# A change to a kernel

A Trainium2 kernel in raw Bass. Each change is traced through the code before it is run; then its result is given, and at the end why.

## The inputs

From the reference program:

~~~python
D_MODEL = 1024
BATCH = 1
SEQ = 256
DEPTH = 1
DEC_BATCH = 8
DEC_SEQ = 4
PAST_LEN = 2048
PAGE_SIZE = 128
D_RNN = D_MODEL
N_GATE_BLOCKS = 8
GATE_BLOCK = D_RNN // N_GATE_BLOCKS
CONV_A_WIDTH = 4
RG_C = 8.0
D_CONF = D_MODEL
CONF_WIDTH = 31
N_EXPERTS = 32
TOP_K = 4
D_EXPERT = D_MODEL
SWIGLU_LIMIT = 7.0
SWIGLU_ALPHA = 1.702
EPS = 1e-6
D_IN = D_RNN + 2 * D_CONF + 2 * D_MODEL
kernel_name = 'hawk_conformer_moe_parallel_step'
_drawn_inputs = setup_inputs
def setup_inputs(seed: int = 0) -> dict:
    key = jax.random.key(seed)
    ks = jax.random.split(key, 40)
    f32 = jnp.float32
    nrm = lambda k, shape, s: jax.random.normal(k, shape, f32) * s
    L = DEPTH
    lam_u = jax.random.uniform(ks[10], (L, D_RNN), f32, minval=0.9, maxval=0.999)
    lam_s = lam_u ** (1.0 / RG_C)
    return {
        'x_prompt': nrm(ks[0], (BATCH, SEQ, D_MODEL), 1.0),
        'x_sample': nrm(ks[1], (DEC_BATCH, DEC_SEQ, D_MODEL), 1.0),
        'state_conv_a': nrm(ks[2], (L, DEC_BATCH, CONV_A_WIDTH - 1, D_RNN), 1.0),
        'state_h': nrm(ks[3], (L, DEC_BATCH, D_RNN), 0.5),
        'state_conf': nrm(ks[4], (L, DEC_BATCH, CONF_WIDTH - 1, D_CONF), 0.5),
        'g_mix': 1.0 + nrm(ks[5], (L, D_MODEL), 0.02),
        'w_in': nrm(ks[6], (L, D_MODEL, D_IN), D_MODEL ** -0.5),
        'w_conv_a': nrm(ks[7], (L, CONV_A_WIDTH, D_RNN), CONV_A_WIDTH ** -0.5),
        'b_conv_a': nrm(ks[8], (L, D_RNN), 0.02),
        'w_rg_a': nrm(ks[9], (L, N_GATE_BLOCKS, GATE_BLOCK, GATE_BLOCK), GATE_BLOCK ** -0.5),
        'b_rg_a': nrm(ks[11], (L, D_RNN), 0.02),
        'w_rg_x': nrm(ks[12], (L, N_GATE_BLOCKS, GATE_BLOCK, GATE_BLOCK), GATE_BLOCK ** -0.5),
        'b_rg_x': nrm(ks[13], (L, D_RNN), 0.02),
        'rg_lambda': jnp.log(lam_s) - jnp.log1p(-lam_s),
        'w_conf_dw': nrm(ks[14], (L, CONF_WIDTH, D_CONF), CONF_WIDTH ** -0.5),
        'b_conf_dw': nrm(ks[15], (L, D_CONF), 0.02),
        'g_conf_ln': 1.0 + nrm(ks[16], (L, D_CONF), 0.02),
        'b_conf_ln': nrm(ks[17], (L, D_CONF), 0.02),
        'w_conf_pw': nrm(ks[18], (L, D_CONF, D_MODEL), D_CONF ** -0.5),
        'b_conf_pw': nrm(ks[19], (L, D_MODEL), 0.02),
        'w_out': nrm(ks[20], (L, D_MODEL, D_MODEL), D_MODEL ** -0.5),
        'g_ffn': 1.0 + nrm(ks[21], (L, D_MODEL), 0.02),
        'w_router': nrm(ks[22], (L, D_MODEL, N_EXPERTS), D_MODEL ** -0.5),
        'b_router': nrm(ks[23], (L, N_EXPERTS), 0.01),
        'w_gate': nrm(ks[24], (L, N_EXPERTS, D_MODEL, D_EXPERT), D_MODEL ** -0.5),
        'b_gate': nrm(ks[25], (L, N_EXPERTS, D_EXPERT), 0.02),
        'w_up': nrm(ks[26], (L, N_EXPERTS, D_MODEL, D_EXPERT), D_MODEL ** -0.5),
        'b_up': nrm(ks[27], (L, N_EXPERTS, D_EXPERT), 0.02),
        'w_down': nrm(ks[28], (L, N_EXPERTS, D_EXPERT, D_MODEL), D_EXPERT ** -0.5),
        'b_down': nrm(ks[29], (L, N_EXPERTS, D_MODEL), 0.02),
        'g_final': 1.0 + nrm(ks[30], (D_MODEL,), 0.02),
    }
def setup_inputs(seed=0):
    import zlib
    import numpy as np
    out = dict(_drawn_inputs(seed))
    spreads = {}
    factors = {'b_rg_a': 12.833,
     'b_conf_ln': 3.131,
     'b_router': 3.109,
     'b_gate': 6.605,
     'b_up': 8.0,
     'b_down': 6.285,
     'g_final': 21.28,
     'b_rg_x': 5.056}
    for name, (base, spread) in spreads.items():
        noise = np.random.default_rng([zlib.crc32(name.encode()), seed]).standard_normal(out[name].shape)
        drawn = base * np.exp(spread * noise) if base else spread * noise
        out[name] = __import__('jax').numpy.asarray(drawn.astype(out[name].dtype))
    for name, factor in factors.items():
        out[name] = (out[name] * factor).astype(out[name].dtype)
    return out
~~~

## The kernel

This version passes the check below. Parts that the changes do not touch are left out, as marked.

~~~python
from contextlib import ExitStack
import numpy as np
import concourse.bass as bass
from concourse import mybir
from concourse.alu_op_type import AluOpType as ALU
ACT = mybir.ActivationFunctionType
F32 = mybir.dt.float32
BF16 = mybir.dt.bfloat16
I32 = mybir.dt.int32
AX_X = mybir.AxisListType.X
P = 128
D = 1024
NT = D // P
T_P = 256
SEQS, STEPS = 8, 4
T_S = SEQS * STEPS
T = T_P + T_S
TILES = 3
T_PAD = TILES * P
KA, KC = 4, 31
HA, HC = KA - 1, KC - 1
E = 32
CAP = 64
# ... lines 24 to 28 left out
SLOTS = 6
KQ = NT // 2
SLOT = 4096
MIX_CHUNKS = 14
EARLY = 8
AHEAD = 5
TILE_ORDER = (2, 0, 1)
BK_GU, BK_D, BK_X, BK_SEL, BK_HT, BK_OUT = 0, 2, 3, 4, 5, 6
BANKS = 7
# ... lines 38 to 62 left out
JOBS = mixer_jobs()
JOB = {name: j for j, (name, _) in enumerate(JOBS)}
def emptied_before(j, who):
    return sum(w == who for _, w in JOBS[:j + 1])
def build(nc, A, O):
    with ExitStack() as ctx:
        def sb(name, shape, dt=F32):
            return ctx.enter_context(nc.sbuf_tensor(name, shape, dt))
        def sem(name):
            return ctx.enter_context(nc.semaphore(name))
        ring = sb("ring", [P, SLOTS, SLOT])
        acc = sb("acc", [P, TILES, D])
        par = sb("par", [P, NT, N_PAR])
        w_rg = sb("w_rg", [P, 2, NT, P])
        w_rt = sb("w_rt", [P, NT, E])
# ... lines 78 to 81 left out
        ones = sb("ones", [P, P])
# ... lines 83 to 85 left out
        st_rows = sb("st_rows", [P, D])
        tri = sb("tri", [P, P], BF16)
        tri_s = sb("tri_s", [P, P], BF16)
        ones_h = sb("ones_h", [P, P], BF16)
        h0 = sb("h0", [P, NT, SEQS])
# ... lines 91 to 97 stand in the diff
        rank = sb("rank", [P, TILES, E])
# ... lines 99 to 105 stand in the diff
            at[0] += words
            assert at[0] <= WS, at
            return ws[:, at[0] - words:at[0]]
# ... lines 109 to 143 left out
        new_cols = ig_w[:, D:D + NT * N_NEW].rearrange("p (c t) -> p c t", c=NT)
        silu = [vx_w[:, TW + c * T:TW + (c + 1) * T] for c in range(NT - 1)] + [sg_w[:, T:2 * T]]
        v_sum = xc_w[:, 2 * T_S * KC:2 * T_S * KC + T]
        v_sq = silu[0:NT - 1] + [sg_w[:, 0:T]]
# ... lines 148 to 160 stand in the diff
        h_rest = hid_t_w[:, 0:D]
        y_e = take(D)
        first_gu = ws[:, at[0]:at[0] + SLOT]
        g_e = take(512)
# ... lines 165 to 167 left out
        take(SLOT - 4 * 512)
        sel = take(2 * TILES * CAP // 2).bitcast(BF16).rearrange("p (i b s) -> p i b s", b=2, i=TILES)
        sel_w_w = take(TILES * 2 * CAP)
        sel_w = sel_w_w.rearrange("p (i d s) -> p i d s", i=TILES, d=2)
# ... lines 172 to 183 stand in the diff
        conv_ps = ps[:, BANKS, :].rearrange("p (n t) -> p n t", n=2)
        inv_ps = ps[:, BANKS, 0:T]
        s_x = [sem(f"x{i}_loaded") for i in range(TILES)]
# ... lines 187 to 190 left out
        s_gain = sem("g_mix_loaded")
        s_rt = sem("router_and_g_ffn_loaded")
        s_bias = [sem(f"{n}_bias_loaded") for n in ("gate", "up", "down")]
# ... lines 194 to 200 stand in the diff
        s_wrg = sem("gate_blocks_loaded")
        landed = [sem(f"slot{s}_landed") for s in range(SLOTS)]
        used = sem("chunks_used")
        filled = sem("psum_filled")
        empt_a = sem("psum_emptied_by_scalar")
        empt_v = sem("psum_emptied_by_vector")
# ... lines 207 to 211 left out
        s_sq = sem("squares_summed")
# ... lines 213 to 242 left out
        s_low = sem("h_low_parts_ready")
# ... lines 244 to 249 left out
        s_slotg = sem("slot_gains_ready")
# ... lines 251 to 273 left out
        s_sc = sem("output_spread_to_tokens")
# ... lines 275 to 289 left out
        w_gate = A["w_gate"][0].rearrange("e (q p k) n -> e q p (k n)", q=2, k=KQ)
        w_up = A["w_up"][0].rearrange("e (q p k) n -> e q p (k n)", q=2, k=KQ)
        w_down = A["w_down"][0].rearrange("e (q p k) n -> e q p (k n)", q=2, k=KQ)
        HALF = SLOT // 2
# ... lines 294 to 297 left out
        def w_in_cols(n, h):
            if n < 4:
                return D + h * D + n * 256
            return [0, 0, 3 * D, 3 * D, 4 * D, 4 * D][n - 4] + (n % 2) * 512 + h * 256
# ... lines 302 to 311 stand in the diff
            return (MIX_CHUNKS + m) % SLOTS
        def landed_by(m0, e=0):
            n = MIX_CHUNKS + m0
# ... lines 315 to 321 stand in the diff
        CONV_MID = 2 * (KC // 2) + 4
        N_STORES, N_ST = 16 * 3, 16 * (SEQS + 3)
# ... lines 324 to 327 left out
        def more_pieces(eng, most, piece, before=None, after=None):
# ... lines 329 to 341 left out
        with nc.Block() as block:
            @block.sync
            def _(sp):
                for i in range(2):
                    sp.dma_start(acc[:, i, :], A["x_prompt"][0, i * P:(i + 1) * P, :]).then_inc(s_x[i], 16)
                for n in range(MIX_CHUNKS):
                    if n == 2:
                        sp.dma_start(sta_rows[0:SEQS * HA, :], flat(A["state_conv_a"][0])).then_inc(s_sta, 16)
                        sp.dma_start(sta_rows[SEQS * HA:SEQS * KA, :], A["state_h"][0]).then_inc(s_sta, 16)
                        sp.dma_start(stc_rows[0:SEQS * HC // 2],
                                     flat(A["state_conf"][0]).rearrange("(h p) d -> p h d", h=2)).then_inc(s_stc, 16)
                    if n == 4:
                        for m, name in enumerate(("w_rg_a", "w_rg_x")):
                            sp.dma_start(w_rg[:, m], A[name][0].rearrange("n c d -> c n d")).then_inc(s_wrg, 16)
                        sp.dma_start(w_rt[:].rearrange("p (q k) e -> p q k e", q=2),
                                     A["w_router"][0].rearrange("(q p k) e -> p q k e", q=2, k=KQ)).then_inc(s_rt, 16)
                        sp.dma_start(b_rt[:], A["b_router"].to_broadcast([P, E])).then_inc(s_rt, 16)
                        sp.dma_start(g_ffn[:].rearrange("p (q k) -> p q k", q=2),
                                     A["g_ffn"][0].rearrange("(q p k) -> p q k", q=2, k=KQ)).then_inc(s_rt, 16)
                    if n >= SLOTS:
                        sp.wait_ge(filled, JOB[LAST_FILL[n - SLOTS]] + 1)
                    for h in range(2):
                        if n < 10:
                            c = w_in_cols(n, h)
                            dst = slot_half(n, h).rearrange("p (k n) -> p k n", k=NT)
                            sp.dma_start(dst, w_in[:, :, c:c + 256]).then_inc(s_va if n + h == 0 else landed[n % SLOTS], 16)
                        elif n < 12:
                            k = 4 * (n - 10) + 2 * h
                            dst = slot_half(n, h).rearrange("p (k n) -> p k n", k=2)
                            sp.dma_start(dst, w_pw[:, k:k + 2, :]).then_inc(landed[n % SLOTS], 16)
                        else:
                            dst = slot_half(n, h).rearrange("p (k n) -> p k n", k=4)
# ... lines 374 to 387 stand in the diff
                    load(e, m, slot_of(m), "gu", q)
                load_gu(0, 1)
                def load_early(k):
                    sp.dma_start(early_down[k], w_down[EARLY, k // KQ, :, k % KQ * D:(k % KQ + 1) * D]).then_inc(s_early, 16)
                sp.wait_ge(empt_a, EA("st1"))
                sp.dma_start(flat(O[4][0]), st_rows[0:HC, :]).then_inc(s_st, 16)
                for s in range(SEQS):
                    sp.dma_start(O[7][0][s, HC - STEPS:, :], st_rows[R_VS + s * STEPS:R_VS + (s + 1) * STEPS, :]).then_inc(s_st, 16)
                sp.dma_start(flat(O[2][0]), st_rows[R_XP:R_XS, :]).then_inc(s_st, 16)
                sp.dma_start(flat(O[5][0]), st_rows[R_XS:N_NEW, :]).then_inc(s_st, 16)
                sp.wait_ge(filled, JOB["i7"] + 1)
# ... lines 399 to 403 left out
                sp.wait_ge(filled, JOB["gb7"] + 1)
                sp.wait_ge(s_hs, 1)
                for h in range(2):
                    sp.dma_start(spare[:, h * HALF:(h + 1) * HALF],
                                 w_down[EARLY, 1, :, h * HALF:(h + 1) * HALF]).then_inc(s_early, 16)
                load_gu(0, 3)
                load_gu(1, 0)
                sp.wait_ge(filled, JOB["ho1"] + 1)
# ... lines 412 to 424 stand in the diff
                most = longest(sp)
# ... lines 426 to 432 stand in the diff
                        load(e, gu_chunk(e, q), slot_of(gu_chunk(EARLY + 2, q)), "gu", q)
                    for q in range(2):
                        load(e - 1, d_chunk(e - 1, q), slot_of(d_chunk(EARLY + 1, q)), "d", q)
                w_last = A["w_down"][0][E - 1].rearrange("(q p k) n -> q p k n", q=2, k=KQ)
                for c in range(2):
                    m = d_chunk(E - 1, c)
                    sp.wait_ge(used, m - SLOTS + 1)
                    for q in range(2):
                        here = (s_right, s_last)[q] if c else s_left
                        sp.dma_start(slot_half(MIX_CHUNKS + m, q).rearrange("p (k n) -> p k n", k=KQ),
                                     w_last[q, :, :, c * 512:(c + 1) * 512]).then_inc(here, 16)
# ... lines 444 to 453 left out
            def _(pool):
                pool.memset(ident[:], 0.0).then_inc(s_seed, 1)
                pool.memset(tri[:], 1.0).then_inc(s_seed, 1)
                pool.memset(ones[:], 1.0 / D).then_inc(s_const, 1)
# ... lines 458 to 523 left out
                pool.dma_start(O[7][0][:, 0:HC - STEPS, :], A["state_conf"][0][:, STEPS:HC, :]).then_inc(s_store, 16)
# ... lines 525 to 540 left out
                    if c > 1:
                        pool.wait_ge(s_vsq, c - 1)
                    pool.tensor_tensor(v_sq[0], v_sq[0], v_sq[c], ALU.add).then_inc(s_vsq, 1)
# ... lines 544 to 551 stand in the diff
                act.dma_start(acc[0:T_S, 2, :], flat(A["x_sample"])).then_inc(s_x[2], 16)
                act.dma_start(g_mix[:], A["g_mix"][0].rearrange("(p k) -> p k", k=NT)).then_inc(s_gain, 16)
                act.wait_ge(s_const, 1)
                act.activation(stat[:, 8 * TILES - 1:], ones[:, 0:1], ACT.Sqrt)
                def empty(name):
                    act.wait_ge(filled, JOB[name] + 1)
                    return bank(JOB[name])
                def square(i, dst, sums):
                    act.activation(dst, acc[:, i, :], ACT.Square, accum_out=stat[:, sums + i:sums + i + 1]).then_inc(s_sq, 1)
# ... lines 561 to 564 left out
                for i in range(TILES):
# ... lines 566 to 568 left out
                    if i:
                        act.wait_ge(s_sq, i)
# ... lines 571 to 574 left out
                for c in range(NT):
# ... lines 576 to 583 left out
                    if c == 0:
                        act.wait_ge(s_lam, 1)
                        act.activation(lamw[:, 1, :], lamw[:, 0, :], ACT.Exp, scale=-1.0).then_inc(s_lexp, 1)
# ... lines 587 to 630 left out
                for h in range(2):
                    act.copy(st_rows[0:N_NEW, h * 512:(h + 1) * 512], empty(f"st{h}")[0:N_NEW, :]).then_inc(empt_a, 1)
# ... lines 633 to 641 left out
                for h in range(2):
                    for c in range(4 * h, 4 * h + 4):
                        act.activation(aa[:, c, :], rt[:, c, :], ACT.Exp, scale=lamw[:, 4, c:c + 1]).then_inc(ord_a, 1)
                    act.wait_ge(ord_a, 4 * h + 4)
                    for c in range(4 * h, 4 * h + 4):
                        act.activation(rt[:, c, :], rt[:, c, :], ACT.Tanh, scale=lamw[:, 5, c:c + 1]).then_inc(s_aw, 1)
# ... lines 648 to 654 left out
                def h_part(n, i, s):
                    rows = P if i < 2 else (3 - s) * T_S
# ... lines 657 to 660 left out
                    else:
                        act.wait_ge(s_rest, n + 1)
                        ins = act.copy(part, h_rest[0:rows, :])
                    ins.then_inc(s_split, 1)
                for n, i in enumerate((2, 0)):
                    if i == 2:
# ... lines 667 to 680 stand in the diff
                    act.wait_ge(s_rawr, c + 1)
                    act.copy(h_split[:, 1, 1, half(c)], h_rest[:, half(c)]).then_inc(s_raw, 1)
                act.wait_ge(empt_v, EV("out10"))
# ... lines 684 to 686 left out
                act.wait_ge(empt_v, EV("out11"))
                raw_high(1)
                square_half(1, 13).then_inc(s_sq, 1)
                act.wait_ge(s_ms, 2 * TILES)
                act.activation(stat[:, 19:20], stat[:, 16:17], ACT.Sqrt, scale=1.0 / D).then_inc(s_root, 1)
                raw_mid(1)
                act.wait_ge(s_hn, TILES)
                act.activation(inv_b[:, 0, :], ones_h[:], ACT.Copy, scale=stat[:, 22:23]).then_inc(s_invb, 1)
                act.wait_ge(s_invb, 1)
                act.activation(inv_r, inv_b[:, 0, :], ACT.Identity, bias=stat[:, 22:23], scale=-1.0).then_inc(s_invb, 1)
# ... lines 697 to 699 left out
                act.activation(inv_b[:, 2, :], inv_b[:, 1, :], ACT.Identity, bias=inv_r[:, 0:1], scale=-1.0).then_inc(s_invb, 1)
                for n, i in enumerate(TILE_ORDER):
                    act.wait_ge(s_neg, n + 1)
                    act.activation(comb[:, i, :], lg[:, i, 0:E], ACT.Exp, bias=stat[:, i:i + 1]).then_inc(s_exp, 1)
# ... lines 704 to 706 left out
                def turned(k, b):
                    act.wait_ge(s_htp, k + 1)
                    act.copy(hid_t[:, b], ps[:, BK_HT, :].rearrange("p (k q s) -> p k q s", k=KQ, q=2)).then_inc(s_hts, 1)
                def sigmoid(k):
# ... lines 711 to 713 left out
                    act.activation(sig_e, g_e, ACT.Sigmoid, scale=ALPHA).then_inc(s_sig, 1)
                def selection(g):
                    act.wait_ge(s_stp, g + 1)
                    act.copy(sel_t, ps[:, BK_SEL, 0:T_PAD]).then_inc(s_sts, 1)
                def output(k, d, last_chunk, bk=BK_D):
                    if type(k) is int and k == EARLY:
                        act.wait_ge(s_dearly, 1)
                    else:
                        act.wait_ge(used, last_chunk + 1)
# ... lines 723 to 730 left out
                def expert(e, b, pair):
                    if b == 0:
                        selection(pair - 1)
                    turned(e - 1, 1 - b)
                    sigmoid(e)
                    if type(e) is not int or e < E - 1:
                        output(e - 1, 1 - b, d_chunk(e - 1, 1))
                most = longest(act)
                for e in range(2, EARLY + 2):
                    expert(e, e % 2, e // 2)
                with act.Fori(EARLY // 2 + 1, E // 2 - 1) as pair:
# ... lines 742 to 747 stand in the diff
                output(E - 2, 0, d_chunk(E - 2, 1))
                def last_output(c, halves, done):
                    act.wait_ge(used, d_chunk(E - 1, c) + 1)
                    for h in halves:
                        ins = act.copy(y_e[CAP:2 * CAP, c * 512 + h * 256:c * 512 + (h + 1) * 256],
# ... lines 753 to 762 left out
                def last_square(i, c):
# ... lines 764 to 767 left out
                    at = (12, 0)[c] + i
                    ins = act.activation(h_tok[:, i, c * 512:(c + 1) * 512], acc[:, i, c * 512:(c + 1) * 512], ACT.Square,
                                         accum_out=stat[:, at:at + 1])
                    if c == 1:
                        ins.then_inc(s_sq, 1)
                def last_root(i):
                    act.wait_ge(s_ms, 2 * TILES + i + 1)
                    act.activation(stat[:, 6 + i:7 + i], stat[:, 3 + i:4 + i], ACT.Sqrt, scale=1.0 / D).then_inc(s_root, 1)
# ... lines 776 to 791 left out
            def _(pe):
                def fill(name):
# ... lines 794 to 837 left out
                def turn_states():
# ... lines 839 to 844 left out
                    rows = SEQS * HC // 2
                    for i in range(4):
                        z = fill(f"stc{i}")
                        for c in range(2):
                            for h in range(2):
                                src = stc_rows[0:rows, h, (2 * i + c) * P:(2 * i + c + 1) * P]
# ... lines 851 to 899 left out
                for c in range(NT):
# ... lines 901 to 904 left out
                    ins.then_inc(filled, 1)
                pe.wait_ge(s_hs, 1)
                for h in range(2):
# ... lines 908 to 910 left out
                    ins.then_inc(filled, 1)
                for n in (12, 13):
                    pe.wait_ge(landed[n % SLOTS], mix_landed(n))
# ... lines 914 to 916 left out
                def out_rows(i, halves=(0, 1)):
                    for h in halves:
# ... lines 919 to 922 left out
                        ins.then_inc(filled, 1)
# ... lines 924 to 926 left out
                def turn_h(i, h, ready):
                    pe.wait_ge(*ready)
                    z = fill(f"ht{i}{'ab'[h]}")
                    for k in range(4):
                        ins = turn(z[:, k * P:(k + 1) * P], acc[:, i, cols(4 * h + k)])
                    ins.then_inc(filled, 1)
# ... lines 933 to 939 stand in the diff
                    z = fill(f"logits{i}")
                    for h in range(2):
                        ins = logits_half(i, h, z)
                    ins.then_inc(filled, 1)
# ... lines 944 to 949 left out
                ins.then_inc(filled, 1)
# ... lines 951 to 959 left out
                ins.then_inc(filled, 1)
# ... lines 961 to 971 left out
                ins.then_inc(filled, 1)
# ... lines 973 to 981 left out
                for i in range(TILES + 1):
                    for j in range(min(i + 1, TILES)):
                        rows = P if j < 2 else T_S
# ... lines 985 to 1016 left out
                def gather_pair(e, half):
                    if half == 0:
                        pe.wait_ge(s_sel, e)
                        if type(e) is int and e == 2:
                            pe.wait_ge(s_split, 2 * TILES)
                            pe.wait_ge(s_low, TILES)
                            pe.wait_ge(s_zrow, 1)
                    pe.wait_ge(s_xe, e + half)
                    gather_half(BK_X, half)
                def gate_up_bias(k, b, m, bk=BK_GU):
                    if m == 0:
                        pe.wait_ge(s_pick, k + 1)
                    if not (type(k) is int and k < 2):
                        pe.wait_ge((s_gc, s_uc)[m], k)
# ... lines 1031 to 1046 stand in the diff
                    for q in range(4):
                        if q == 2:
                            gate_up_bias(k, b, 1)
                        gate_up_chunk(b, q, slots[q], fills[q])
# ... lines 1051 to 1080 left out
                def down_rows(b, k0, rows, bk=BK_D):
                    for k, w in enumerate(rows, k0):
                        for h in range(2):
# ... lines 1084 to 1093 stand in the diff
                        if gathered is not None:
                            gather_pair(gathered, q)
                        if q == 0:
# ... lines 1097 to 1103 stand in the diff
                    if i == 0:
                        pe.wait_ge(s_y, k + 1)
                        pe.wait_ge(s_sts, g + 1)
                    if bk is None:
                        bk = BK_OUT
# ... lines 1109 to 1114 left out
                    else:
                        for c in range(4):
                            ins = nc.tensor.matmul(ps[c * T_S:(c + 1) * T_S, bk, 0:256], sel_t[:, 2 * P:T],
                                                   y_e[:, c * 256:(c + 1) * 256], start=True, stop=True)
                    ins.then_inc(s_sc, 1)
                def slots_from(m0, n):
# ... lines 1121 to 1126 stand in the diff
                keep_warm(ps[:, BK_X, :], 4)
                pe.wait_ge(s_selp, 1)
                pe.wait_ge(s_invb, 4)
                slot_factors(inv_ps[:, 0:2 * CAP])
                pe.wait_ge(s_split, 2 * (TILES - 1))
                pe.wait_ge(s_low, TILES - 1)
# ... lines 1133 to 1135 left out
                gather_half(BK_X, 1)
                gather_half(BK_SEL, 0)
                pe.wait_ge(empt_v, EV("rank"))
                slots, fills = slots_from(0, 7), fills_from(0, 7)
# ... lines 1140 to 1164 stand in the diff
                            (lambda: hidden_ready(e - 1)) if b else None)
                    if b == 0:
                        hidden_ready(e - 1)
                        turn_selection(e - 1, pair - 1)
                    turn_hidden(e - 1)
                    if type(e) is not int or e < E - 1:
                        if type(e) is int and e - 1 == EARLY:
                            gather_pair(e + 1, 0)
                            down_bias(EARLY, 1 - b)
                            pe.wait_ge(s_early, 96)
                            down_rows(1 - b, 0, early_down[0:4])
                            gather_pair(e + 1, 1)
                            down_rows(1 - b, 4, early_down[4:]).then_inc(s_dearly, 1)
                        else:
                            down(e - 1, 1 - b, *ring_place(d_chunk, e - 1, 2, since), gathered=e + 1 if b else None)
                most = longest(pe)
                for e in range(2, EARLY + 2):
                    expert(e, e % 2, e // 2)
# ... lines 1183 to 1189 stand in the diff
                down_chunk(0, 0, slots[0], fills[0])
                hidden_ready(E - 1)
                turn_selection(E - 1, E // 2 - 1)
                turn_hidden(E - 1)
                down_chunk(0, 1, slots[1], fills[1])
                slots, fills = ring_place(d_chunk, E - 1, 2, None)
# ... lines 1196 to 1203 left out
                def last_bias(c):
                    for h in range(2):
                        at = c * 512 + h * 256
                        nc.tensor.matmul(ps[h * CAP:(h + 1) * CAP, last_ps[c], 0:256], pick[:, 1, 1, :],
                                         bias[:, 2, at:at + 256], start=True, stop=False)
                def last_spread(i, c):
                    n = min(P, T - i * P)
                    ins = nc.tensor.matmul(ps[0:n, OUT_BANKS[i] + c, :], sel_t[:, i * P:i * P + n],
                                           y_e[:, c * 512:(c + 1) * 512], start=True, stop=True)
                    ins.then_inc((s_sca, s_sc)[c], 1)
                pe.wait_ge(s_hts, E)
                pe.wait_ge(s_pickd, E)
                pe.wait_ge(s_xe, E)
                last_bias(0)
                pe.wait_ge(s_left, 32)
                for q in range(2):
                    ins = last_down(0, q)
                ins.then_inc(used, 1)
                pe.wait_ge(s_y, E - 1)
# ... lines 1223 to 1226 left out
                last_down(1, 1).then_inc(used, 1)
# ... lines 1228 to 1253 left out
            def _(dve):
# ... lines 1255 to 1324 left out
                with dve.Fori(0, NT // 2) as half:
# ... lines 1326 to 1328 left out
                    for j in range(KC):
                        past = 0
                        if j == KC // 2:
# ... lines 1332 to 1339 left out
                            past = 4
                        elif j > KC // 2:
                            past = 4
# ... lines 1343 to 1391 left out
                first = slice(T_P, T, STEPS)
# ... lines 1393 to 1399 left out
                for c in range(NT):
                    V.scalar_tensor_tensor(mt[:, c, :], full(f"pw{c}")[:, 0:T], par[:, c, B_PW:B_PW + 1], gate_b[:, c, :],
                                           ALU.add, ALU.mult).then_inc(empt_v, 1)
                    dve.wait_ge(empt_v, EV(f"pw{c}"))
                    V.tensor_tensor(mt[:, c, :], mt[:, c, :], gate_a[:, c, :], ALU.add).then_inc(s_m, 1)
                dve.wait_ge(s_m, NT)
                V.memset(h_rows[3 * T_S:, :], 0.0).then_inc(s_zrow, 1)
                def complete(i, halves=(0, 1)):
                    if i == 2:
# ... lines 1409 to 1412 left out
                        ins.then_inc(empt_v, 1)
                        return
                    for h in halves:
                        a = acc[:, i, h * 512:(h + 1) * 512]
                        V.tensor_tensor(a, full(f"out{i}{h}"), a, ALU.add).then_inc(empt_v, 1)
                def repeat_samples():
                    dve.wait_ge(empt_v, EV("out2"))
# ... lines 1420 to 1422 left out
                def h_factor(n, i):
                    dve.wait_ge(s_root, TILES + n + 2)
# ... lines 1425 to 1431 stand in the diff
                def rest(n, i):
                    dve.wait_ge(s_split, 2 * n + 1)
                    if 0 < n:
                        dve.wait_ge(s_low, n)
                    if n == TILES - 1:
                        dve.wait_ge(s_rawl, 2)
                    rows = h_rows_of(i, 1)[0]
# ... lines 1439 to 1441 left out
                def low(n, i):
                    dve.wait_ge(s_split, 2 * n + 2)
                    rows, part = h_rows_of(i, 2)
                    mid = h_split[:, 1, i, :] if i < 2 else h_rows[0:rows, :]
                    V.tensor_tensor(part, h_rest[0:rows, :], mid, ALU.subtract).then_inc(s_low, 1)
                def choose(n, i):
                    dve.wait_ge(s_hn, n + 1)
                    V.scalar_tensor_tensor(lg[:, i, 0:E], full(f"logits{i}")[:, 0:E], stat[:, 21 + i:22 + i], b_rt[:], ALU.mult,
                                           ALU.add).then_inc(empt_v, 1)
                    dve.wait_ge(empt_v, EV(f"logits{i}"))
# ... lines 1452 to 1454 left out
                    V.tensor_scalar(mask_h[:, i, :], lgr[:, i, 0:E], 3.0e38, None, ALU.is_equal).then_inc(s_mask, 1)
                    V.tensor_scalar(stat[:, i:i + 1], top[:, i, 0:1], -1.0, None, ALU.mult).then_inc(s_neg, 1)
# ... lines 1457 to 1461 left out
                def half(c):
                    return slice(c * 512, (c + 1) * 512)
# ... lines 1464 to 1535 left out
                def pair_ps(m, k):
                    bk = BK_OUT if type(k) is int and k == 1 else BK_GU
# ... lines 1538 to 1611 left out
                def expert(e, b, pair):
                    adds = b == 1 and not (type(pair) is int and pair == 0)
                    if adds:
                        add_tile(pair - 1, 0)
                    clamp_gate(e, gu_chunk(e, 1))
                    if adds:
                        add_tile(pair - 1, 1)
                        add_tile(pair - 1, 2)
                    clamp_up(e, gu_chunk(e, 3))
                    if b == 1:
                        take_pair(e + 1, 0)
                    hidden(e)
                    if type(e) is not int or e < E - 2:
                        pick_gate_up(e + 2, b)
                        if b == 0:
                            for n in range(2):
                                select(e + (2 + n), n, rank)
                    select_weighted(e, b, pair, rank)
                    if b == 1:
                        take_pair(e + 1, 1)
# ... lines 1632 to 1656 left out
                def last_mean(i):
                    dve.wait_ge(s_sq, 2 * TILES + i + 1)
                    V.tensor_scalar(stat[:, 3 + i:4 + i], stat[:, i:i + 1], stat[:, 12 + i:13 + i], D * EPS, ALU.add,
                                    ALU.add).then_inc(s_ms, 1)
                dve.wait_ge(used, d_chunk(E - 1, 1) + 1)
                V.tensor_copy(y_e[CAP:2 * CAP, 768:1024], ps[CAP:2 * CAP, BK_D, 0:256]).then_inc(s_yb, 1)
# ... lines 1663 to 1670 left out
                def next_ranks(r):
                    dve.wait_ge(s_cnt, r)
                    V.tensor_scalar(rnk2[:, :, :], rnk2[:, :, :], -float(CAP), None, ALU.add).then_inc(s_cnt, 1)
# ... lines 1674 to 1687 left out
                def norm_again():
                    dve.wait_ge(s_fin, TILES)
                    V.memset(stat[:, 12:13], 0.0).then_inc(s_sum, 1)
# ... lines 1691 to 1697 stand in the diff
                norm_rows(2, 2 * TILES + 3)
                more_pieces(dve, most, piece, next_ranks, norm_again)
# ... lines 1700 to 1718 left out
~~~

## The check

Each version is built for the chip and then run in the instruction-level simulator with its race detector on. The run must end, and the outputs must be finite and agree with the reference within bounds. A version can fail by a data race, a semaphore race, a deadlock, NaN or inf, wrong values, a read of memory that it has not written, or a refusal by the build. The simulator fills memory that was never written with NaN and refuses most reads of bytes that still belong to an earlier tile. The race detector takes semaphore waits and drains, with what follows from them, as order. Queue order serves between TensorE's matmuls and transposes, except in the row-tile case below; on another engine it does not order a compute instruction's write after an earlier compute instruction's read, whatever the distance. It also counts as data races, when nothing orders them, two engines on one PSUM bank and 32-partition quadrant, reads included; two matmuls from different row tiles of one tiling mode into one bank and quadrant; and two Pool instructions in which different Q7 cores both read or both write the same 16 partitions, the cores being counted from each operand's start partition. A wait on an engine's compute instruction covers its earlier compute instructions. Most reads of SBUF or PSUM bytes last written under another tensor's name are refused, padding included.

## Change 1, to the kernel above

~~~diff
--- before.py
+++ after.py
@@ -91,7 +91,6 @@
         stat = sb("stat", [P, 8 * TILES])
         lamw = sb("lamw", [P, 6, NT])
         lg = sb("lg", [P, TILES, E + 4])
-        lgr = sb("lgr", [P, TILES, E + 4])
         top = sb("top", [P, TILES, 8])
         mask_h = sb("mask_h", [P, TILES, E], BF16)
         comb = sb("comb", [P, TILES, E])
@@ -99,7 +98,7 @@
         rnk2 = sb("rnk2", [P, TILES, E])
         counts = sb("counts", [P, E + 1], I32)
         cntf = sb("cntf", [P, E + 1])
-        WS = 21504
+        WS = 22144
         ws = sb("ws", [P, WS])
         at = [0]
         def take(words):
@@ -148,13 +147,14 @@
         at[0] = 0
         h_tok = take(SLOT)[:, 0:TILES * D].rearrange("p (i d) -> p i d", i=TILES)
         h_cm_w = take(NT * T_PAD)
-        h_cm = h_cm_w.rearrange("p (k t) -> p k t", k=NT)
+        h_cm = h_cm_w.rearrange("p (i k t) -> p i k t", i=TILES, k=NT)
         spare = ws[:, 0:SLOT]
         g_fin = ws[:, SLOT:SLOT + D]
         w_rg_w = w_rg[:].rearrange("p m c n -> p (m c n)")
         h_split = take(3 * 2 * D // 2).bitcast(BF16).rearrange("p (s i d) -> p s i d", s=3, i=2)
         h_rows = take(D // 2).bitcast(BF16)
-        x_e = take(2 * NT * CAP).rearrange("p (k b s) -> p k b s", b=2, k=NT)
+        x_e_w = take(2 * NT * CAP)
+        x_e = x_e_w.rearrange("p (k b s) -> p k b s", b=2, k=NT)
         hid_t_w = take(2 * NT * CAP)
         hid_t = hid_t_w.rearrange("p (b k q s) -> p b k q s", b=2, k=KQ, q=2)
         st_h = hid_t_w[:, 0:D]
@@ -172,12 +172,14 @@
         inv_b = sel_w_w[:, 0:3 * P // 2].bitcast(BF16).rearrange("p (s t) -> p s t", s=3)
         inv_r = sel_w_w[:, 3 * P // 2:3 * P // 2 + P]
         sel_t = take(T_PAD)
+        lgr = sel_t[:, 0:TILES * (E + 4)].rearrange("p (i e) -> p i e", i=TILES)
         pick = take(2 * 2 * CAP // 2).bitcast(BF16).rearrange("p (b m s) -> p b m s", b=2, m=2)
-        early_down = [w_rg_w[:, 0:D], w_rg_w[:, D:2 * D], ws[:, SLOT + D:SLOT + 2 * D], st_rows[:, :]]
+        early_down = [w_rg_w[:, 0:D], w_rg_w[:, D:2 * D], h_cm_w[:, 0:D], st_rows[:, :]]
         early_down += [spare[:, k * D:(k + 1) * D] for k in range(4)]
-        assert at[0] <= WS - 2 * D
-        ahead = ws[:, WS - 2 * D:WS]
-        ahead_rows = [ahead[:, 0:D], ahead[:, D:2 * D], ws[:, SLOT + 2 * D:SLOT + 3 * D]]
+        assert at[0] <= WS - 3 * D
+        ahead = ws[:, WS - 3 * D:WS]
+        ahead_rows = [ahead[:, 0:D], ahead[:, D:2 * D], ahead[:, 2 * D:3 * D], h_cm_w[:, 2 * D:3 * D]]
+        first_down_rows = [h_cm_w[:, D:2 * D], y_e]
         ps = ctx.enter_context(nc.psum_tensor("ps", [P, 8, 512], F32))
         def bank(j):
             return ps[:, j % BANKS, :]
@@ -194,7 +196,11 @@
         s_part = sem("bias_parts_steps")
         s_btab = sem("bias_tables_ready")
         s_zrow = sem("spare_rows_cleared")
-        s_gfin = sem("g_final_loaded")
+        s_gfin = sem("g_final_row_loaded")
+        s_gps = sem("g_final_half_spread")
+        s_gsb = sem("g_final_half_in_sbuf")
+        s_fdr = sem("last_rows_of_first_down_loaded")
+        s_half = sem("first_half_of_early_chunks_used")
         s_early = sem("early_down_rows_loaded")
         s_ahead = sem("rows_of_one_down_chunk_loaded_ahead")
         s_first = sem("first_chunk_loaded")
@@ -302,10 +308,14 @@
         def later(e, n):
             return 2 if type(e) is not int or e > n else 0
         def gu_chunk(e, q):
-            return 6 * e - 3 + q - later(e, EARLY + 1)
+            return 6 * e - 3 + q - later(e, EARLY + 1) - (type(e) is not int or e > AHEAD + 1)
         def d_chunk(e, q):
-            return 6 * e + 7 + q - later(e, EARLY) - (4 if type(e) is int and e == E - 1 else 0)
+            past = type(e) is not int or e > AHEAD or (e, q) == (AHEAD, 1)
+            return 6 * e + 7 + q - later(e, EARLY) - past - (4 if type(e) is int and e == E - 1 else 0)
         N_CHUNKS = d_chunk(E - 1, 1) + 1
+        SHORT = d_chunk(0, 1)
+        BY_HALVES = range(SLOTS, 2 * SLOTS - 1)
+        HALVED = [m for m in BY_HALVES if m != SHORT]
         def mix_landed(n):
             return 32 * (n // SLOTS + 1) - (16 if n % SLOTS == 0 else 0)
         def slot_of(m):
@@ -315,7 +325,8 @@
             in_mixer = (MIX_CHUNKS - 1 - n % SLOTS) // SLOTS + 1
             held = 16 if n % SLOTS == 0 else 0
             apart = 16 if type(m0) is int and m0 >= N_CHUNKS and slot_of(m0) in (slot_of(N_CHUNKS - 2), slot_of(N_CHUNKS - 1)) else 0
-            return 32 * in_mixer + 16 * (n // SLOTS + 1 - in_mixer) + 16 * e - held - apart
+            halved = 16 * sum(m <= m0 and slot_of(m) == slot_of(m0) for m in HALVED)
+            return 32 * in_mixer + 16 * (n // SLOTS + 1 - in_mixer) + 16 * e - held - apart + halved
         LAST_FILL = ["vb1", "vb3", "vb5", "vb7", "xa3", "xa7", "ga3", "ga7", "gb3", "gb7", "pw7", "pw7", "out10", "out11"]
         EA = lambda name: emptied_before(JOB[name], "a")
         EV = lambda name: emptied_before(JOB[name], "v")
@@ -374,14 +385,19 @@
                             cols = slice((n - 12) * 512, (n - 11) * 512)
                             sp.dma_start(dst, w_out[:, 4 * h:4 * h + 4, cols]).then_inc(landed[n % SLOTS], 16)
                 def load(e, m, slot, kind, q):
+                    src = (w_gate, w_up)[q // 2][e, q % 2] if kind == "gu" else w_down[e, q]
+                    if type(m) is int and m in BY_HALVES:
+                        sp.wait_ge(s_half, m - SLOTS + 1)
+                        sp.dma_start(ring[:, slot, 0:HALF], src[:, 0:HALF]).then_inc(landed[slot], 16)
+                        if m == SHORT:
+                            return
+                        sp.wait_ge(used, m - SLOTS + 1)
+                        sp.dma_start(ring[:, slot, HALF:], src[:, HALF:]).then_inc(landed[slot], 16)
+                        return
                     if type(m) is int and m < SLOTS:
                         sp.wait_ge(filled, JOB[LAST_FILL[MIX_CHUNKS - SLOTS + m]] + 1)
                     else:
                         sp.wait_ge(used, m - SLOTS + 1)
-                    if kind == "d" and type(e) is int and (e, q) == (AHEAD, 0):
-                        sp.dma_start(ring[:, slot, 3 * D:4 * D], w_down[e, q, :, 3 * D:4 * D]).then_inc(landed[slot], 16)
-                        return
-                    src = (w_gate, w_up)[q // 2][e, q % 2] if kind == "gu" else w_down[e, q]
                     sp.dma_start(ring[:, slot, :], src).then_inc(landed[slot], 16)
                 def load_gu(e, q):
                     m = q - 1 if e == 0 else gu_chunk(e, q)
@@ -412,13 +428,17 @@
                 sp.wait_ge(s_m, NT)
                 for h in range(2):
                     sp.dma_start(first_gu[:, h * HALF:(h + 1) * HALF], w_gate[0, 0, :, h * HALF:(h + 1) * HALF]).then_inc(s_first, 16)
+                sp.dma_start(first_down_rows[1], w_down[0, 1, :, 3 * D:4 * D]).then_inc(s_fdr, 16)
+                sp.wait_ge(filled, JOB["logits2"] + 1)
+                sp.dma_start(ahead_rows[3], w_down[AHEAD, 0, :, 3 * D:4 * D]).then_inc(s_ahead, 16)
                 load_gu(1, 1)
+                sp.wait_ge(filled, JOB["logits0"] + 1)
+                load_early(2)
                 sp.wait_ge(filled, JOB["out11"] + 1)
                 load_gu(1, 2)
-                sp.dma_start(ahead, w_down[AHEAD, 0, :, 0:2 * D]).then_inc(s_ahead, 16)
+                sp.dma_start(ahead, w_down[AHEAD, 0, :, 0:3 * D]).then_inc(s_ahead, 16)
                 sp.wait_ge(filled, JOB["logits1"] + 1)
-                load_early(2)
-                sp.dma_start(ahead_rows[2], w_down[AHEAD, 0, :, 2 * D:3 * D]).then_inc(s_ahead, 16)
+                sp.dma_start(first_down_rows[0], w_down[0, 1, :, 2 * D:3 * D]).then_inc(s_fdr, 16)
                 load_gu(1, 3)
                 for q in range(2):
                     load(0, d_chunk(0, q), slot_of(d_chunk(0, q)), "d", q)
@@ -426,7 +446,7 @@
                 for e in range(2, EARLY + 2):
                     for q in range(4):
                         load_gu(e, q)
-                    for q in range(2 if e - 1 != EARLY else 0):
+                    for q in () if e - 1 == EARLY else (1,) if e - 1 == AHEAD else (0, 1):
                         load(e - 1, d_chunk(e - 1, q), slot_of(d_chunk(e - 1, q)), "d", q)
                 with sp.Fori(EARLY + 2, E) as e:
                     for q in range(4):
@@ -544,8 +564,10 @@
                 pool.wait_ge(empt_a, EA("ho1"))
                 pool.dma_start(O[3][0], st_h[0:1, :]).then_inc(s_store, 16)
                 pool.dma_start(O[6][0], st_h[1:1 + SEQS, :]).then_inc(s_store, 16)
-                pool.wait_ge(filled, JOB["logits1"] + 1)
-                pool.dma_start(g_fin, A["g_final"].rearrange("(a d) -> a d", a=1).to_broadcast([P, D])).then_inc(s_gfin, 16)
+                pool.wait_ge(filled, JOB["ht2b"] + 1)
+                pool.wait_ge(s_sq, TILES + 1)
+                pool.wait_ge(s_low, 1)
+                pool.dma_start(acc[T_S:T_S + 1, 2, :], A["g_final"].rearrange("(a d) -> a d", a=1)).then_inc(s_gfin, 16)
                 pool.wait_ge(s_store, N_STORES)
             @block.scalar
             def _(act):
@@ -667,14 +689,14 @@
                         act.wait_ge(s_rep, 1)
                     else:
                         act.wait_ge(empt_v, EV("out01"))
-                    square(i, y_e, 12)
+                    square(i, x_e_w, 12)
                     root(i, TILES + n + 1, 15)
                     for s in range(2):
                         h_part(n, i, s)
                 def half(c):
                     return slice(c * 512, (c + 1) * 512)
                 def square_half(c, at):
-                    return act.activation(y_e[:, half(c)], acc[:, 1, half(c)], ACT.Square, accum_out=stat[:, at:at + 1])
+                    return act.activation(x_e_w[:, half(c)], acc[:, 1, half(c)], ACT.Square, accum_out=stat[:, at:at + 1])
                 def raw_high(c):
                     act.copy(h_split[:, 0, 1, half(c)], acc[:, 1, half(c)]).then_inc(s_raw, 1)
                 def raw_mid(c):
@@ -742,6 +764,9 @@
                     for b in range(2):
                         expert(pair * 2 + b, b, pair)
                 for e in range(E - 2, E):
+                    act.wait_ge(s_gps, e - E + 3)
+                    act.activation(g_fin[:, (e - E + 2) * 512:(e - E + 3) * 512], ps[:, BANKS, :], ACT.Copy,
+                                   scale=float(D)).then_inc(s_gsb, 1)
                     expert(e, e % 2, e // 2)
                 selection(E // 2 - 1)
                 turned(E - 1, 1)
@@ -933,7 +958,7 @@
                 def logits_half(i, h, z):
                     pe.wait_ge(empt_v, EV(f"ht{i}{'ab'[h]}"))
                     for k in range(4 * h, 4 * h + 4):
-                        ins = nc.tensor.matmul(z[:, 0:E], h_cm[:, k, i * P:(i + 1) * P], w_rt[:, k, :],
+                        ins = nc.tensor.matmul(z[:, 0:E], h_cm[:, i, k, :], w_rt[:, k, :],
                                                start=(k == 0), stop=(k == NT - 1))
                     return ins
                 def logits(i):
@@ -1031,16 +1056,18 @@
                     for h in range(2):
                         nc.tensor.matmul(ps[h * CAP:(h + 1) * CAP, bk + m, :], pick[:, b, 0, :],
                                          bias[:, m, h * 512:(h + 1) * 512], start=True, stop=False)
-                def gate_up_rows(b, q, w, last=False, bk=BK_GU):
+                def gate_up_rows(b, q, w, last=False, bk=BK_GU, halves=False):
                     w = w.rearrange("p (k n) -> p k n", k=KQ)
                     for t in range(KQ):
                         for h in range(2):
+                            if h == 0 and t == KQ // 2 and halves:
+                                ins.then_inc(s_half, 1)
                             ins = nc.tensor.matmul(ps[h * CAP:(h + 1) * CAP, bk + q // 2, :], x_e[:, KQ * (q % 2) + t, b, :],
                                                    w[:, t, h * 512:(h + 1) * 512], start=False, stop=(last and t == KQ - 1))
                     return ins
-                def gate_up_chunk(b, q, slot, fill, bk=BK_GU, last=None):
+                def gate_up_chunk(b, q, slot, fill, bk=BK_GU, last=None, halves=False):
                     pe.wait_ge(landed[slot], fill)
-                    gate_up_rows(b, q, ring[:, slot, :], q % 2 == 1 if last is None else last, bk).then_inc(used, 1)
+                    gate_up_rows(b, q, ring[:, slot, :], q % 2 == 1 if last is None else last, bk, halves).then_inc(used, 1)
                 def gate_up(k, b, slots, fills, spread=None, early_waits=None, paired=True):
                     gate_up_bias(k, b, 0)
                     pe.wait_ge(s_xe, k + (2 - b if paired else 1))
@@ -1084,10 +1111,9 @@
                             ins = nc.tensor.matmul(ps[h * CAP:(h + 1) * CAP, bk, :], hid_t[:, b, k % KQ, k // KQ, :],
                                                    w[:, h * 512:(h + 1) * 512], start=False, stop=(k == NT - 1))
                     return ins
-                def down_chunk(b, q, slot, fill, bk=BK_D, ahead=()):
+                def down_chunk(b, q, slot, fill, bk=BK_D):
                     pe.wait_ge(landed[slot], fill)
                     rows = [ring[:, slot, t * D:(t + 1) * D] for t in range(4)]
-                    rows[0:len(ahead)] = ahead
                     down_rows(b, 4 * q, rows, bk).then_inc(used, 1)
                 def down(k, b, slots, fills, gathered=None):
                     for q in range(2):
@@ -1097,7 +1123,12 @@
                             down_bias(k, b)
                         if type(k) is int and (k, q) == (AHEAD, 0):
                             pe.wait_ge(s_ahead, 32)
-                            down_chunk(b, q, slots[q], fills[q], ahead=ahead_rows)
+                            down_rows(b, 0, ahead_rows)
+                        elif type(k) is int and (k, q) == (0, 1):
+                            pe.wait_ge(s_fdr, 32)
+                            pe.wait_ge(landed[slots[q]], fills[q])
+                            here = [ring[:, slots[q], t * D:(t + 1) * D] for t in range(2)]
+                            down_rows(b, 4, here + first_down_rows).then_inc(used, 1)
                         else:
                             down_chunk(b, q, slots[q], fills[q])
                 def spread_tile(k, g, i, rows=P, bk=None):
@@ -1121,6 +1152,11 @@
                     return [slot_of(m0 + q) for q in range(n)]
                 def fills_from(m0, n, e=0):
                     return [landed_by(m0 + q, e) for q in range(n)]
+                def ring_place(chunk, e, n, since):
+                    if type(e) is int:
+                        return [slot_of(chunk(e, q)) for q in range(n)], [landed_by(chunk(e, q)) for q in range(n)]
+                    first = EARLY + 2 if chunk is gu_chunk else EARLY + 1
+                    return slots_from(chunk(first, 0), n), fills_from(chunk(first, 0), n, since)
                 assert JOB["rank"] % BANKS not in (BK_X, BK_SEL)
                 pe.wait_ge(empt_v, EV("logits1"))
                 pe.wait_ge(s_btab, 3)
@@ -1140,25 +1176,21 @@
                 for m in range(2):
                     gate_up_bias(0, 0, m)
                 pe.wait_ge(s_xe, 1)
-                gate_up_chunk(0, 1, slots[0], fills[0], last=False)
+                gate_up_chunk(0, 1, slots[0], fills[0], last=False, halves=True)
                 pe.wait_ge(s_xe, 2)
                 for q in range(2, 4):
-                    gate_up_chunk(0, q, slots[q - 1], fills[q - 1], last=(q == 3))
+                    gate_up_chunk(0, q, slots[q - 1], fills[q - 1], last=(q == 3), halves=True)
                 for m in range(2):
                     gate_up_bias(1, 1, m, BK_OUT)
-                gate_up_chunk(1, 0, slots[3], fills[3], BK_OUT)
+                for q in range(2):
+                    gate_up_chunk(1, q, slots[3 + q], fills[3 + q], BK_OUT, halves=True)
                 pe.wait_ge(s_first, 32)
                 gate_up_rows(0, 0, first_gu, True).then_inc(s_gu0, 1)
-                for q in range(1, 4):
+                for q in range(2, 4):
                     gate_up_chunk(1, q, slots[3 + q], fills[3 + q], BK_OUT)
                 hidden_ready(0)
                 turn_hidden(0)
-                down(0, 0, slots_from(d_chunk(0, 0), 2), fills_from(d_chunk(0, 0), 2), 2)
-                def ring_place(chunk, e, n, since):
-                    if type(e) is int:
-                        return slots_from(chunk(e, 0), n), fills_from(chunk(e, 0), n)
-                    first = EARLY + 2 if chunk is gu_chunk else EARLY + 1
-                    return slots_from(chunk(first, 0), n), fills_from(chunk(first, 0), n, since)
+                down(0, 0, *ring_place(d_chunk, 0, 2, None), 2)
                 def expert(e, b, pair, since=None):
                     gate_up(e, b, *ring_place(gu_chunk, e, 4, since),
                             (lambda i: spread_tile(e - 2, pair - 1, i)) if b else None,
@@ -1183,7 +1215,14 @@
                 with pe.Fori(EARLY // 2 + 1, E // 2 - 1) as pair:
                     for b in range(2):
                         expert(pair * 2 + b, b, pair, pair * 2 + (b - (EARLY + 2)))
+                pe.wait_ge(s_gfin, 16)
+                pe.wait_ge(s_slotg, 2)
                 for e in range(E - 2, E):
+                    h = e - E + 2
+                    if h:
+                        pe.wait_ge(s_gsb, h)
+                    nc.tensor.matmul(ps[:, BANKS, :], ones[T_S:T_S + 1, :], acc[T_S:T_S + 1, 2, h * 512:(h + 1) * 512],
+                                     start=True, stop=True).then_inc(s_gps, 1)
                     expert(e, e % 2, e // 2)
                 slots, fills = ring_place(d_chunk, E - 2, 2, None)
                 down_bias(E - 2, 0)
@@ -1425,7 +1464,7 @@
                     V.reciprocal(stat[:, 21 + i:22 + i], stat[:, 18 + i:19 + i]).then_inc(s_hn, 1)
                 def take_turned(i, h):
                     z = full(f"ht{i}{'ab'[h]}")[:, :].rearrange("p (k t) -> p k t", k=4)
-                    V.tensor_copy(h_cm[:, 4 * h:4 * h + 4, i * P:(i + 1) * P], z).then_inc(empt_v, 1)
+                    V.tensor_copy(h_cm[:, i, 4 * h:4 * h + 4, :], z).then_inc(empt_v, 1)
                 def h_rows_of(i, s):
                     rows = P if i < 2 else (3 - s) * T_S
                     return rows, (h_split[:, s, i, :] if i < 2 else h_rows[0:rows, :])
@@ -1691,7 +1730,7 @@
                     for i in range(TILES):
                         mean_square(i, 3 * TILES + i + 1, 0)
                         norm_rows(i, 3 * TILES + i + 1)
-                dve.wait_ge(s_gfin, 16)
+                dve.wait_ge(s_gsb, 2)
                 norm_rows(0, 2 * TILES + 1)
                 last_mean(2)
                 norm_rows(1, 2 * TILES + 2)
~~~

### Trace

**Step 1. Hunks in order.**
- `lgr` loses its tensor and becomes part of `sel_t`; `WS` goes from 21504 to 22144.
- `h_cm` becomes `[p, i, k, t]`, and `x_e_w` is named.
- `early_down[2]`, `ahead`, `ahead_rows` and `first_down_rows` get new places.
- New semaphores: `s_gps`, `s_gsb`, `s_fdr`, `s_half`.
- `gu_chunk`, `d_chunk` and `landed_by` are renumbered; `SHORT`, `BY_HALVES` and `HALVED` are new.
- `load` splits some chunks; the SP load order changes.
- Pool loads `g_final` into `acc[T_S:T_S + 1, 2, :]`.
- ACT squares go to `x_e_w`; ACT copies bank 7 into `g_fin`.
- PE reads `h_cm[:, i, k, :]`, increments `s_half`, takes down rows from new places and spreads `g_final` into bank 7.
- DVE writes the new `h_cm` and waits `s_gsb` 2.

**Step 2. Space.** In words: `h_tok` to 4096, `h_cm` to 7168, `h_split` to 10240, `h_rows` to 10752, `x_e` to 11776, `hid_t` to 12800, `y_e` to 13824, first gate chunk to 17920, `sel` to 18112, `sel_w` to 18496, `sel_t` to 18880, `pick` to 19008. `WS - 3 * D` is 19072, so the assert holds. Per partition, `ws` grows by 2560 bytes and `lgr` frees 432. The whole SBUF total cannot be formed from the printed lines.

**Step 3. Is `h_cm` free when weights land in it?** Tile i now fills words i*1024 to (i+1)*1024. Tile 2 gets `ahead_rows[3]` after `JOB["logits2"] + 1`. Tile 0 gets `load_early(2)` after `logits0`, and tile 1 gets `first_down_rows[0]` after `logits1`. Each wait names the matmuls that read that tile. `g_fin` reuses tile 0's words at expert 30, long after expert 8's down product. The `take_turned` and `logits_half` layouts agree.

**Step 4. `y_e` as a weight row.** SP writes it after `s_m` reaches `NT`. The squares no longer write it, and ACT's `output(0)` waits `used` of chunk 8 + 1, which PE gives after reading those rows. `s_fdr` receives two increments of 16, and PE waits 32. The squares now write `x_e_w`. DVE fills `x_e` after gathers that wait for `s_split`, so the overwrite is ordered. Whether mixer data lies in `x_e` or `sel_t` at that time rests on left-out lines.

**Step 5. Chunk numbers.** d(0) is 7 and 8; gu(1) is 3 to 6; gu(2) is 9 to 12. d(4) is 31, 32; gu(6) is 33 to 36; d(5,1) is 30+7+1-1 = 37; gu(7) is 42-3-1 = 38. d(6) is 42, 43; gu(8) is 44 to 47; d(7) is 48, 49; gu(9) is 50 to 53; gu(10) is 60-3-2-1 = 54. d(9) is 58. There is no gap, and this matches the load loop, which drops (5,0) and both of expert 8.

**Step 6. Half loads.** `BY_HALVES` is 6 to 10 and `SHORT` is 8. PE increments `s_half` in chunks 0, 1, 2 and then 3, 4, five in all; the waits are m-5, so 1 to 5. The increment sits on the last matmul of t = 1, and `HALF` = 2048 words is exactly rows 0 and 1. Chunks 6, 7, 9 and 10 give 32 and chunk 8 gives 16; `halved` adds 16 for each of the four. A new increment on `landed[slot]` comes only after `s_half`, so after PE passed the slot's earlier wait. Chunk 8's second half is neither loaded nor read. Chunk 6 needs `used` 1, and PE reaches that with chunks 0 to 2 loaded earlier, so there is no cycle.

**Step 7. `ahead`.** `s_ahead` gets 16 from `ahead_rows[3]` and 16 from the three-row DMA; PE waits 32. The DMA waits for `out11`, after which the output product's operands have been read.

**Step 8. `g_final` in `acc` row 32.** Among the earlier accesses are the squares (`s_sq` 4), the PE turns (`ht2b`), and the split by ACT and DVE. `low(0)` waits `s_split` 2, so `s_low` 1 covers those. Printed later users read row 32 only as an unused row. `add_tile`'s body is left out. The matmul has K = 1, both operands start at partition 32, and the output is 512 fp32 columns in one bank, which is legal. 1/1024 and the scale 1024 cancel exactly.

**Step 9. Who else uses bank 7 (`ps[:, BANKS, :]`)?** `BK_OUT` is 6. Expert 1's up product goes to `bk + m` = 7. For tiles 0 and 1, `spread_tile` yields 128 tokens by 1024 columns with one `s_sc` increment at the end. The Trainium skill's PSUM page gives a bank 512 fp32 values per partition, so one call fills two banks. It starts at `BK_OUT` = 6, banks 0 and 1 hold the running gate and up sums, and 7 is the only bank after 6. The matmul lines themselves are left out, so this is deduced from shape.

**Step 10. First spread, h = 0.** It comes before expert 30, which has b = 0 and no output spread. Expert 29's tile 2 spread into bank 6 needs the earlier adds out of the way; its wait is not printed. Nothing printed fails here.

**Step 11. Second spread, h = 1.** PE waits `s_gsb` 1, writes bank 7, increments `s_gps` to 2 and enters `expert(31, 1, 15)`. ACT waits `s_gps` 2 and reads `ps[:, BANKS, :]`, giving `s_gsb` 2. What keeps PE's next write to bank 7 behind that read? Expert 31 has b = 1, so `spread_tile(29, 14, 0)` runs inside its `gate_up`, waiting `s_y` 30 and `s_sts` 15. ACT supplies both in `expert(30)`: `selection(14)` and `output(29, ...)`. Both precede the second `g_fin` copy in ACT's program. A wait on them covers earlier ACT instructions only.

**Step 12. Any other path?** `s_pick`, `s_gc`, `s_uc` and `s_xe` guard DVE-side work of earlier experts. `hidden_ready(30)` needs `sigmoid(30)`, which is again in ACT's `expert(30)`. The first printed ACT event after the copy that PE waits for is `turned(30)`, and `turn_hidden(30)` follows `gate_up`. DVE's `add_tile(14, 0)` precedes its `clamp_gate(31)`, so tile 0's spread must come early. DVE waits `s_gsb` 2 only before the final norm, and PE's only `s_gsb` wait is for 1. Nothing found orders ACT's read before PE's overwrite. They also meet in time: `output(29)` releases the spread and then frees ACT for the copy.

**Step 13. Weighing.** Ring numbering, half loads and the reuse of `h_cm` and `y_e` hold. The fault is ACT reading bank 7 for the second half of `g_fin` while PE writes expert pair 14's output into that bank. The skill's PSUM page calls such an overlap a collision, and the checker counts it when unordered. Damaged `g_fin` values would be a consequence. The remaining doubt is the unseen bank index and unseen waits in `spread_tile`. The forecast is a data race on PSUM bank 7.

Verdict before the run: it fails with a data race (chance of passing: 27 in 100).

### Result

The version failed with a data race.

~~~text
PsumBankConflict: PSUM bank conflict (core 0): PE WRITE(ps) and the earlier Activation READ(ps) both use PSUM bank 7, partitions 0-31, and nothing orders them: the earlier instruction is Activation instruction #294 and engine PE is only synchronized with Activation instructions through #293.
Prior Instruction I-1013 : ACT Activation wait:S[g_final_half_spread]>=2 out=[dt.float32@ws_set+4608:[[22144, 128], [1, 512]]] in=[dt.float32@ps_set+3584:[[4096, 128], [1, 512]], 0, 1024, 0] func=ActivationFunctionType.Copy  update:S[g_final_half_in_sbuf]++1
Current Instruction I-3507 :  PE Matmult out=[dt.float32@ps_set+3584:[[4096, 128], [1, 512]]] in=[dt.float32@ws_set+13312:[[22144, 128], [1, 512]], dt.float32@ws_set+18496:[[22144, 128], [1, 128]]] start_tensor_calc=True stop_tensor_calc=True tile_size=(128, 128) tile_position=(0, 0)  update:S[output_spread_to_tokens]++1
~~~

## Trying a fix

Steps 11 and 12 found it: I-1013 is ACT's second `g_fin` copy and I-3507 is PE's tile 0 spread of pair 14, both on bank 7. PE needs `s_gsb` 2 between its second `s_gps` increment and `expert(31, 1, 15)`, beside the existing wait for 1.

~~~diff
--- before.py
+++ after.py
@@ -1224,4 +1224,6 @@
                     nc.tensor.matmul(ps[:, BANKS, :], ones[T_S:T_S + 1, :], acc[T_S:T_S + 1, 2, h * 512:(h + 1) * 512],
                                      start=True, stop=True).then_inc(s_gps, 1)
+                    if h:
+                        pe.wait_ge(s_gsb, 2)
                     expert(e, e % 2, e // 2)
                 slots, fills = ring_place(d_chunk, E - 2, 2, None)
~~~

The spread now follows ACT's completed read. A deadlock is unlikely: ACT reaches that copy after `expert(30)`, whose selection, turned hidden values, gate sums and down product of expert 29 PE has all issued before the wait. No count or space changes. The remaining risk is a later fault that the race hid, in the last products, the final norm with row 32 of `acc`, or the repeated pieces, whose lines are largely left out. Chance of passing: 82 in 100.

The patched version passed the check.

The run confirms that `pe.wait_ge(s_gsb, 2)` closes the race and that no deadlock or fault hidden by it shows; the patched version was not run on a chip. It cures the fault and keeps the gain spread. It also holds back expert 31's products that come before its first `spread_tile`; a wait just before that call would order the same two accesses without holding them (not run). "Pair 14" is inferred, since the spread's matmul lines are left out.

## Why change 1 failed

The rule of one bank and 32-partition quadrant comes from the check: two engines' accesses, reads included, need an order between them. Before the change `g_fin` came by a Pool DMA, so ACT had no gain copy to read from bank 7 beside pair 14's output spread.

A chip would be at risk too (not run): the Trainium skill's PSUM page gives an error and wrong reads for such an overlap, and an earlier spread would overwrite the gain.

The trace in hindsight. The forecast was right, and by the true cause. Step 11 decided it, and the run of the patched version, which adds only the order that the step found missing, bears it out.

Step 4's reason falls short: "DVE fills `x_e` after gathers that wait for `s_split`, so the overwrite is ordered". The printed threshold is `2 * (TILES - 1)` = 4, which covers tiles 2 and 0. Tile 1's squares come later in ACT's program and are covered by `pe.wait_ge(s_invb, 4)`.

Step 9 deduced bank 7 from shape, since the spread's lines were left out; the output address in the message settles it. Step 12's "They also meet in time" goes further than the message, which reports a missing order and not a meeting. Steps 4, 8 and 10 leaned on left-out lines, as did step 12's search for another path. The message settles step 12's, and the passing run shows no fault at the others.

To carry over. When a change borrows a PSUM bank for a side product, list every product that reaches the bank, including one that spills over from the bank before. Then check that the next writer is ordered after the borrower's read, for example by a wait on that read or on a later compute instruction of the reading engine; a wait on an earlier one does not cover it.
